# A change to a kernel

A Trainium2 kernel in raw Bass for eight cores. Each change is traced through the code before it is run; then its result is given, and at the end why.

## The inputs

From the reference program:

~~~python
D_MODEL = 2048
BATCH = 1
SEQ = 8192
DEPTH = 1
N_SUB = 3
D_FF = 5632
POOL_WINDOWS = (2, 4, 8, 16)
POOL_GROUPS = len(POOL_WINDOWS)
POOL_GROUP_W = D_MODEL // 8
POOL_W = POOL_GROUPS * POOL_GROUP_W
HEAD_DIM = 64
N_HEADS = 16
N_KV_HEADS = 2
GQA_GROUP = N_HEADS // N_KV_HEADS
WINDOW = 128
BLK = 128
NUM_BUCKETS = 32
MAX_EXACT = NUM_BUCKETS // 2
REL_MAX_DIST = 128
EPS = 1e-6
NEG_INF = -1e30
IN_SPLITS = (POOL_W, N_HEADS * HEAD_DIM, N_KV_HEADS * HEAD_DIM, N_KV_HEADS * HEAD_DIM, D_MODEL, D_MODEL)
IN_W = sum(IN_SPLITS)
def setup_inputs(seed: int = 0) -> dict:
    key = jax.random.key(seed)
    ks = jax.random.split(key, 24)
    L = DEPTH
    def dense(k, shape, fan_in):
        return jax.random.normal(k, shape, jnp.float32) * (fan_in ** -0.5)
    def gain(k, shape, s=0.05):
        return 1.0 + s * jax.random.normal(k, shape, jnp.float32)
    return {
        "x": jax.random.normal(ks[0], (BATCH, SEQ, D_MODEL), jnp.float32),
        "c": jax.random.normal(ks[1], (BATCH, D_MODEL), jnp.float32),
        "w_ada": dense(ks[2], (L, D_MODEL, 3 * N_SUB * D_MODEL), D_MODEL),
        "b_ada": 0.02 * jax.random.normal(ks[3], (L, 3 * N_SUB * D_MODEL), jnp.float32),
        "g_ffn1": gain(ks[4], (L, D_MODEL)),
        "w_ffn1_gu": dense(ks[5], (L, D_MODEL, 2 * D_FF), D_MODEL),
        "w_ffn1_down": dense(ks[6], (L, D_FF, D_MODEL), D_FF),
        "g_mix": gain(ks[7], (L, D_MODEL)),
        "w_in": dense(ks[8], (L, D_MODEL, IN_W), D_MODEL),
        "pool_mix": dense(ks[9], (L, POOL_GROUPS, POOL_GROUP_W, POOL_GROUP_W), POOL_GROUP_W),
        "pool_scale": gain(ks[10], (L, POOL_W), 0.1),
        "w_pool_up": dense(ks[11], (L, POOL_W, D_MODEL), POOL_W),
        "q_gain": gain(ks[12], (L, HEAD_DIM)),
        "k_gain": gain(ks[13], (L, HEAD_DIM)),
        "sinks": jax.random.normal(ks[14], (L, N_HEADS), jnp.float32),
        "rel_bias": 0.5 * jax.random.normal(ks[15], (NUM_BUCKETS, N_HEADS), jnp.float32),
        "w_attn_up": dense(ks[16], (L, N_HEADS * HEAD_DIM, D_MODEL), N_HEADS * HEAD_DIM),
        "w_o": dense(ks[17], (L, D_MODEL, D_MODEL), D_MODEL),
        "g_ffn2": gain(ks[18], (L, D_MODEL)),
        "w_ffn2_gu": dense(ks[19], (L, D_MODEL, 2 * D_FF), D_MODEL),
        "w_ffn2_down": dense(ks[20], (L, D_FF, D_MODEL), D_FF),
    }
~~~

## The kernel

This version passes the check below. Parts that the changes do not touch are left out, as marked.

~~~python
import contextlib
import numpy as np
import concourse.bass as bass
import concourse.mybir as mybir
from concourse.bass_utils import run_bass_kernel_spmd
F32 = mybir.dt.float32
BF16 = mybir.dt.bfloat16
AF = mybir.ActivationFunctionType
ALU = mybir.AluOpType
D = 2048
NCH = 16
DFF = 5632
NJ = DFF // 128
NG = NJ // 2
TT = 1152
TO = 1024
HALO = 128
EPS = 1e-6
TB1 = [(0, 384), (384, 768), (768, 1152)]
TB2 = [(128, 640), (640, 1152)]
NORM1 = [(0, 384), (384, 768), (768, 1152)]
NORM2 = [(128, 640), (640, 1152), (0, 128)]
SLOT = 4096
NSLOT = 6
NBASE = 4
NCORES = 8
MASKV = -100.0
WINS = (2, 4, 8, 16)
# ... lines 29 to 40 left out
    def up(self, name, key, by=1):
        self.count[name] = self.count.get(name, 0) + by
        self.value[name, key] = self.count[name]
        return self.sems[name], by
    def at(self, name, key):
        if self.dry:
            return None, 1
        return self.sems[name], self.value[name, key]
    def bank(self, key, b=None):
        if b is None:
            b = self.turn
            self.turn = (b + 1) % 7
        before = self.held.get(b)
        self.held[b] = key
        self.held[key] = b
        return b, before
    def empties(self, key, name, at):
        self.emptied[key] = (name, at)
    def empty(self, key):
        return self.at(*self.emptied.get(key, (None, None)))
# ... lines 61 to 70 left out
    slot, before, after, last, phase, n = {}, {}, {}, {}, "f1", 0
# ... lines 72 to 86 left out
    for what, tag in events:
# ... lines 88 to 94 left out
def build_program():
    nc = bass.Bass("TRN2", target_bir_lowering=False)
    def din(name, shape):
        return nc.dram_tensor(name, list(shape), F32, kind="ExternalInput").ap()
    xT_d = din("xT", (D, TT))
    par_d = din("par", (128, 219))
    cpar_d = din("cpar", (128, 65))
    bias_d = din("bias_tab", (128, 4096))
    sink_d = din("sink_tab", (128, 1024))
    w_ada = din("w_ada", (D, 9 * D))
    w_gu = {"f1": din("w_ffn1_gu", (D, 2 * DFF))}
    w_dn = {"f1": din("w_ffn1_down", (DFF, D))}
    w_in = din("w_in", (D, 6400))
    pmix = din("pool_mix", (4, 256, 256))
    wpu = din("w_pool_up", (1024, D))
    wau = din("w_attn_up", (1024, D))
    w_o = din("w_o", (D, D))
    w_gu["f2"] = din("w_ffn2_gu", (D, 2 * DFF))
    w_dn["f2"] = din("w_ffn2_down", (DFF, D))
    yT_d = nc.dram_tensor("yT", [D, TO], F32, kind="ExternalOutput").ap()
    place = [16512]
    def sb(name, shape, dt, at=None):
        size = int(np.prod(shape[1:])) * (4 if dt == F32 else 2)
        if at is None:
            at = place[0]
            place[0] += (size + 31) // 32 * 32
        return nc.alloc_sbuf_tensor_at(name, list(shape), dt, offset=at).ap()
    xT = sb("xT_s", (128, NCH, TT), F32)
    hT = sb("hT", (128, NCH, TT), BF16)
    ring = [sb(f"ring{i}", (128, SLOT), BF16) for i in range(NBASE)]
# ... lines 125 to 128 left out
    sc = sb("sc", (128, 16), BF16)
# ... lines 130 to 148 left out
    PT = [[[sb(f"PT{b}{p}{k}", (128, 512), BF16) for k in range(2)] for p in range(2)] for b in range(2)]
# ... lines 150 to 156 left out
    merged = [[sb(f"merged{i}{j}", (128, TO), BF16) for j in range(2)] for i in range(2)]
# ... lines 158 to 171 left out
    sga_t = [tmpA[:, 0:512], tmpA[:, 512:1024]]
    gt_t = [tmpB[:, 0:512], tmpB[:, 512:1024]]
    xw_t = [tmpC[:, 0:512], tmpC[:, 512:1024]]
    def kview(w):
        return w.rearrange("(kc p) n -> p kc n", p=128)
    def cols(s):
        return s[:, 0:4096].rearrange("p (a b) -> p a b", a=16)
    def rows(s):
        return s[:, 0:4096].rearrange("p (a b) -> p a b", a=2)
    def loads_of(tag, s):
        kind = tag[0]
        if kind == "ada":
            c0 = tag[1] * D + tag[2] * 256
            return [(cols(s), kview(w_ada)[:, :, c0:c0 + 256])]
        if kind in ("f1", "f2"):
            _, part, gi = tag
            if part == "d":
                return [(rows(s), w_dn[kind].rearrange("(j p) n -> p j n", p=128)[:, 2 * gi:2 * gi + 2, :])]
            c0 = gi * 256 + (DFF if part == "u" else 0)
            return [(cols(s), kview(w_gu[kind])[:, :, c0:c0 + 256])]
        if kind == "q":
            c0 = 1024 + tag[1] * 256
            return [(cols(s), kview(w_in)[:, :, c0:c0 + 256])]
        if kind == "k":
            return [(cols(s)[:, :, v * 128 + h * 64:v * 128 + h * 64 + 64],
                     kview(w_in)[:, :, 2048 + v * 64:2048 + v * 64 + 64]) for v in range(2) for h in range(2)]
        if kind == "v":
            return [(s[:, 0:2048].rearrange("p (a b) -> p a b", a=16), kview(w_in)[:, :, 2176:2304])]
        if kind == "u":
            return [(cols(s), kview(w_in)[:, :, tag[1] * 256:(tag[1] + 1) * 256])]
        if kind == "pm":
            return [(s[:, 0:512].rearrange("p (a b) -> p a b", a=2), pmix[tag[1]].rearrange("(k p) n -> p k n", p=128))]
        if kind in ("ga", "gb"):
            c0 = (2304 if kind == "ga" else 4352) + tag[1] * 256
            return [(cols(s), kview(w_in)[:, :, c0:c0 + 256])]
        if kind == "up":
            return [(s[:, 2048 * i:2048 * i + 2048].rearrange("p (a b) -> p a b", a=8),
                     kview(w)[:, :, tag[1] * 256:(tag[1] + 1) * 256]) for i, w in enumerate((wpu, wau))]
        assert kind == "wo"
        return [(rows(s), w_o.rearrange("(j p) n -> p j n", p=128)[:, 2 * tag[1]:2 * tag[1] + 2, :])]
    K = Counts()
    up, at = K.up, K.at
    ring_slot, ring_before, ring_after = {}, {}, {}
# ... lines 215 to 217 left out
        for gi in range(NG + 2):
# ... lines 219 to 223 left out
    def ffn_step(gi, tbs):
        gus = [("gu", gi, jj, tb) for jj in range(2) for tb in range(len(tbs))] if gi < NG else []
        dns = [("dn", gi - 2, m, tb) for m in range(NCH) for tb in range(len(tbs))] if gi >= 2 else []
        per = -(-len(dns) // max(1, len(gus)))
        for i, u in enumerate(gus):
            yield u
            yield from dns[i * per:(i + 1) * per]
        yield from dns[len(gus) * per:]
    def by_pool(f, gi, m):
        return gi >= NG - 2 and m % 3 == 2
    def x_key(f, gi, m, tb):
        return "xp" if by_pool(f, gi, m) else "xd"
# ... lines 236 to 239 left out
    H_BY = ["act" if c % 3 in (0, 1) else "dve" for c in range(NCH)]
    T_BY = ["dve" if c % 3 == 0 else "pool" for c in range(NCH)]
    S_T = {"dve": "nt_d", "pool": "nt_p"}
    S_H = {"act": "h_a", "dve": "h_d"}
    S_SQ = {"act": "sq_a", "dve": "sq_d", "pool": "sq_p"}
    def pe(e):
        def take(tag):
            K.pops.append(("pop", tag))
            s = ring_slot.get(tag, 0)
            e.wait_ge(*at(f"slot{s}", tag))
            return ring[s]
        def give(tag, name, key):
            K.pops.append(("rel", tag))
            K.release[tag] = (name, key)
        def ada(i, cb):
            t = cols(take(("ada", i, cb)))
            if cb == 0:
                _, before = K.bank(("ada", i), 7)
                if before is None:
                    e.wait_ge(*at("sc", 0))
                else:
                    e.wait_ge(*K.empty(before))
            for mm in range(2):
                ch = cb * 2 + mm
                for kc in range(16):
                    o = e.matmul(banks[7][:, ch:ch + 1], t[:, kc, mm * 128:(mm + 1) * 128], sc[:, kc:kc + 1],
                                 start=kc == 0, stop=kc == 15)
                o.then_inc(*up("ada", (i, cb, mm)))
            give(("ada", i, cb), "ada", (i, cb, 1))
        def stats(k, tbs):
            first = k == 0
            for by in ("act",) if first else ("act", "dve", "pool"):
                e.wait_ge(*at(S_SQ[by], (k, max(c for c in range(NCH) if sq_by(c, first) == by))))
            if first:
                e.wait_ge(*at("const", 0))
# ... lines 275 to 280 left out
        def h_ready(k, b0):
            e.wait_ge(*at("h_a", (k, b0, 15)))
            e.wait_ge(*at("h_d", (k, b0, 14)))
        def ffn(f, k, tbs, norm, hook):
            seen = set()
            tiles = {}
            for gi in range(NG + 2):
                for u, g, a, tb in ffn_step(gi, tbs):
                    b0, b1 = tbs[tb]
                    n = b1 - b0
                    if u == "gu":
                        jj = a
                        for part in "gu":
                            if (part, g) not in tiles:
                                tiles[part, g] = cols(take((f, part, g)))
                            if tb not in seen:
                                seen.add(tb)
                                h_ready(k, b0)
                            key = (f, part, g, jj, tb)
                            b, before = K.bank(key)
                            if before is not None:
                                e.wait_ge(*K.empty(before))
                            for kc in range(16):
                                o = e.matmul(banks[b][:, 0:n], tiles[part, g][:, kc, jj * 128:(jj + 1) * 128], hT[:, kc, b0:b1],
                                             start=kc == 0, stop=kc == 15)
                            o.then_inc(*up("gu", key))
                    else:
                        m = a
                        if ("d", g) not in tiles:
                            tiles["d", g] = rows(take((f, "d", g)))
                        if m == 0:
                            e.wait_ge(*at("act", (f, g, 1, tb)))
                        key = (f, "d", g, m, tb)
                        b, before = K.bank(key)
                        e.wait_ge(*K.empty(before))
                        for jj in range(2):
                            o = e.matmul(banks[b][:, 0:n], tiles["d", g][:, jj, m * 128:(m + 1) * 128], act[g % 3][jj][:, b0:b1],
                                         start=jj == 0, stop=jj == 1)
                        o.then_inc(*up("dn", key))
                if gi < NG:
                    for part in "gu":
                        give((f, part, gi), "gu", (f, part, gi, 1, len(tbs) - 1))
                if gi >= 2:
                    give((f, "d", gi - 2), "dn", (f, "d", gi - 2, 15, len(tbs) - 1))
                for i, cb in hook[gi]:
                    ada(i, cb)
        def qk_norm(unit):
            name, c, tb, pss, n, i = unit
            key = ("ss", name, c, tb)
            b, before = K.bank(key)
            e.wait_ge(*K.empty(before))
            e.wait_ge(*at("q_sq", (name, c, tb)))
            e.matmul(banks[b][:, 0:n], bones, sq2[i][:, 0:n], start=True, stop=True).then_inc(*up("ss", (name, c, tb)))
        def project(t, cc, name, c, tb, b0, b1):
            key = (name, c, tb)
            b, before = K.bank(key)
            if before is not None:
                e.wait_ge(*K.empty(before))
            for kc in range(16):
                o = e.matmul(banks[b][:, 0:b1 - b0], t[:, kc, cc * 128:(cc + 1) * 128], hT[:, kc, b0:b1],
                             start=kc == 0, stop=kc == 15)
            o.then_inc(*up("proj", key))
        for cb in range(8):
            ada(0, cb)
        stats(0, TB1)
        for cb in range(8):
# ... lines 347 to 350 left out
        for (b0, _) in NORM2:
            h_ready(1, b0)
        pend, n_unit = None, 0
        for qp in range(4):
            t = cols(take(("q", qp)))
            for cc in range(2):
                for tb, (b0, b1) in enumerate(TB2):
                    c = 2 * qp + cc
                    project(t, cc, "q", c, tb, b0, b1)
                    if pend:
                        qk_norm(pend)
                    pend = ("q", c, tb, 0, b1 - b0, n_unit % 2)
                    n_unit += 1
            give(("q", qp), "proj", ("q", 2 * qp + 1, 1))
        t = cols(take(("k",)))
        for v in range(2):
            for tb, (b0, b1) in enumerate(TB1):
                project(t, v, "k", v, tb, b0, b1)
                qk_norm(pend)
                pend = ("k", v, tb, 0, b1 - b0, n_unit % 2)
                n_unit += 1
        give(("k",), "proj", ("k", 1, 2))
        qk_norm(pend)
        t = take(("v",))[:, 0:2048].rearrange("p (a b) -> p a b", a=16)
        for b4 in range(3):
            b, before = K.bank(("v", b4))
            e.wait_ge(*K.empty(before))
            for bb in range(4 if b4 < 2 else 1):
                t9 = b4 * 4 + bb
                for kc in range(16):
                    o = e.matmul(banks[b][:, bb * 128:(bb + 1) * 128], hT[:, kc, t9 * 128:(t9 + 1) * 128], t[:, kc, :],
                                 start=kc == 0, stop=kc == 15)
            o.then_inc(*up("proj", ("v", b4)))
        give(("v",), "proj", ("v", 2))
        def scores(v, n):
            for p in range(2):
                for kb in range(2):
# ... lines 388 to 394 left out
        def weighted(v, n):
            bo, before = K.bank(("o", v, n))
            e.wait_ge(*K.empty(before))
            bd, before = K.bank(("dd", v, n))
            e.wait_ge(*K.empty(before))
            pt = PT[(8 * v + n) % 2]
            e.wait_ge(*at("pt_d", (v, n)))
            e.wait_ge(*at("pt_p", (v, n, 1)))
            for p in range(2):
                for kb in range(2):
                    e.matmul(banks[bo][p * 64:(p + 1) * 64, :], vS[:, n + kb, v * 64:(v + 1) * 64], pt[p][kb],
                             start=kb == 0, stop=kb == 1, tile_position=(0, p * 64))
                for kb in range(2):
                    o = e.matmul(banks[bd][p * 64:(p + 1) * 64, :], ones[:, 0:64], pt[p][kb],
                                 start=kb == 0, stop=kb == 1, tile_position=(0, p * 64))
            o.then_inc(*up("ov", (v, n)))
# ... lines 411 to 418 left out
                    weighted(v, n - 1)
            weighted(v, 7)
        for g in range(4):
            t = cols(take(("u", g)))
            tp = take(("pm", g))[:, 0:512].rearrange("p (a b) -> p a b", a=2)
            for cc in range(2):
                for tb, (b0, b1) in enumerate(TB1):
                    project(t, cc, "u", 2 * g + cc, tb, b0, b1)
                ada(7, 2 * g + cc)
            e.wait_ge(*at("pooled", 2 * g + 1))
            for cc2 in range(2):
                for tb in range(2):
# ... lines 431 to 433 left out
                    for cc in range(2):
                        o = e.matmul(banks[b], tp[:, cc, cc2 * 128:(cc2 + 1) * 128], pooled[cc][:, tb * 512:(tb + 1) * 512],
                                     start=cc == 0, stop=cc == 1)
                    o.then_inc(*up("proj", key))
            give(("u", g), "proj", ("u", 2 * g + 1, 2))
            give(("pm", g), "proj", ("pm", 2 * g + 1, 1))
        e.wait_ge(*at("mixed", (7, 1)))
        e.wait_ge(*at("attn", (1, 7)))
        def gates(mp):
            tga, tgb = cols(take(("ga", mp))), cols(take(("gb", mp)))
            s = take(("up", mp))
            tup = [s[:, 2048 * i:2048 * i + 2048].rearrange("p (a b) -> p a b", a=8) for i in range(2)]
            for mm in range(2):
                for tb, (b0, b1) in enumerate(TB2):
                    o0, o1 = b0 - HALO, b1 - HALO
                    for what in ("ga", "yp", "gb", "ya"):
                        key = (what, mp, mm, tb)
                        b, before = K.bank(key)
                        e.wait_ge(*K.empty(before))
                        w = slice(mm * 128, (mm + 1) * 128)
                        if what in ("ga", "gb"):
                            t = tga if what == "ga" else tgb
                            for kc in range(16):
                                o = e.matmul(banks[b], t[:, kc, w], hT[:, kc, b0:b1], start=kc == 0, stop=kc == 15)
                        else:
                            t, src = (tup[0], mixedT) if what == "yp" else (tup[1], qa)
                            for kc in range(8):
                                o = e.matmul(banks[b], t[:, kc, w], src[:, kc, o0:o1], start=kc == 0, stop=kc == 7)
                        o.then_inc(*up("gate", key))
            give(("ga", mp), "gate", ("ga", mp, 1, 1))
            give(("gb", mp), "gate", ("gb", mp, 1, 1))
            give(("up", mp), "gate", ("ya", mp, 1, 1))
        def output(mp):
            t = rows(take(("wo", mp)))
            for m in range(NCH):
                for tb in range(2):
                    if m == 0:
                        e.wait_ge(*at("merged", (mp, 1, tb)))
                    key = ("wo", mp, m, tb)
                    b, before = K.bank(key)
                    e.wait_ge(*K.empty(before))
                    for jj in range(2):
                        o = e.matmul(banks[b], t[:, jj, m * 128:(m + 1) * 128], merged[mp % 2][jj][:, tb * 512:(tb + 1) * 512],
                                     start=jj == 0, stop=jj == 1)
                    o.then_inc(*up("wo", key))
            give(("wo", mp), "wo", ("wo", mp, 15, 1))
        for mp in range(9):
            if mp < 8:
                gates(mp)
# ... lines 483 to 497 left out
    NORMS = [(0, 0, TT, TB1, NORM1), (1, 0, TT, TB1, NORM2), (2, HALO, TT, TB2, TB2)]
# ... lines 499 to 505 left out
    def all_rstd(e, k):
        e.wait_ge(*at("rs", (k, NORMS[k][3][-1][0])))
# ... lines 508 to 575 left out
        for i, (name, c, tb, n) in enumerate(units):
# ... lines 577 to 627 left out
        def gates(mp):
            for mm in range(2):
                for tb in range(2):
                    at_ = (mp, mm, tb)
                    for i, what in enumerate(("ga", "gb")):
                        b = K.held.get((what, *at_), 0)
                        e.wait_ge(*at("gate", (what, *at_)))
                        if at_ > (0, 0, 0):
                            n = 4 * mp + 2 * mm + tb - 1
                            e.wait_ge(*at("gm", (i, n // 4, n // 2 % 2, n % 2)))
                        e.activation(out=sga_t[i], in_=banks[b], func=AF.Sigmoid).then_inc(*up("sig", (what, *at_)))
                        K.empties((what, *at_), "sig", (what, *at_))
# ... lines 640 to 654 left out
        for mp in range(9):
# ... lines 656 to 660 left out
        ffn("f2", 2, TB2)
    def vector(e):
        def mods(i):
            e.wait_ge(*at("ada", (i, 7, 1)))
            o = e.tensor_tensor(out=mod[:, i * 16:(i + 1) * 16], in0=banks[7][:, 0:16], in1=bada[:, i * 16:(i + 1) * 16], op=ALU.add)
            k = i // 3
            if i % 3 == 0:
# ... lines 668 to 762 left out
        for i, (name, c, tb, b0, b1) in enumerate(units):
# ... lines 764 to 839 left out
        def gates(mp):
            for mm in range(2):
                for tb in range(2):
                    at_ = (mp, mm, tb)
                    for i, (y, s) in enumerate((("yp", "ga"), ("ya", "gb"))):
                        b = K.held.get((y, *at_), 0)
                        e.wait_ge(*at("sig", (s, *at_)))
                        e.wait_ge(*at("gate", (y, *at_)))
                        if i == 0 and at_ > (0, 0, 0):
                            n = 4 * mp + 2 * mm + tb - 1
                            e.wait_ge(*at("merged", (n // 4, n // 2 % 2, n % 2)))
                        e.tensor_tensor(out=gt_t[i], in0=sga_t[i], in1=banks[b], op=ALU.mult).then_inc(*up("gm", (i, *at_)))
                        K.empties((y, *at_), "gm", (i, *at_))
                    if mp >= 2 and mm == 0 and tb == 0:
                        e.wait_ge(*at("wo", ("wo", mp - 2, 15, 1)))
                    e.wait_ge(*at("gm", (1, *at_)))
                    e.tensor_tensor(out=merged[mp % 2][mm][:, tb * 512:(tb + 1) * 512], in0=gt_t[0], in1=gt_t[1],
                                    op=ALU.add).then_inc(*up("merged", at_))
# ... lines 858 to 870 left out
        for mp in range(9):
# ... lines 872 to 884 left out
    def gpsimd(e):
        def load(event):
            for tag in ring_after.get(event, ()):
                s = ring_slot[tag]
                if ring_before[tag] is not None:
                    e.wait_ge(*at(*K.release[ring_before[tag]]))
                    e.wait_ge(*at(f"slot{s}", ring_before[tag]))
                if event == ("phase", "f2") and s >= NBASE:
                    e.wait_ge(*at("gate", ("ya", 7, 1, 1)))
                    e.wait_ge(*at("wo", ("wo", 7, 15, 1)))
                for dst, src in loads_of(tag, ring[s]):
                    e.dma_start(out=dst, in_=src).then_inc(*up(f"slot{s}", tag, 16))
        def norm(k):
            _, t0, t1, tbs, blocks = NORMS[k]
            if k:
                h_free(e, k)
                for c in range(NCH):
                    if sq_by(c, False) == "pool":
                        x_ready(e, k, c)
                        e.tensor_tensor(out=hT[:, c, t0:t1], in0=xT[:, c, t0:t1], in1=xT[:, c, t0:t1],
                                        op=ALU.mult).then_inc(*up("sq_p", (k, c)))
            if k == 0:
                for cb in range(8):
                    load(("rel", ("ada", 1, cb)))
            all_rstd(e, k)
            for bi, (b0, b1) in enumerate(blocks):
                for c in range(NCH):
                    if T_BY[c] == "pool":
                        t_free(e, k, blocks, bi, c)
                        x_ready(e, k, c)
                        e.tensor_tensor(out=nrm_t[c % 4][:, 0:b1 - b0], in0=xT[:, c, b0:b1], in1=rstd_of(b0, b1),
                                        op=ALU.mult).then_inc(*up("nt_p", (k, b0, c)))
        def ffn(f, tbs, hook):
            for gi in range(NG + 2):
                for u, g, a, tb in ffn_step(gi, tbs):
                    if u == "dn" and by_pool(f, g, a):
                        b0, b1 = tbs[tb]
                        e.wait_ge(*at("xo", (f, "d", g, a, tb)))
                        e.wait_ge(*at(x_key(f, g - 1, a, tb), (f, g - 1, a, tb)))
                        e.tensor_tensor(out=xT[:, a, b0:b1], in0=xT[:, a, b0:b1], in1=xo[(a // 3 + tb) % 2][:, 0:b1 - b0],
                                        op=ALU.add).then_inc(*up("xp", (f, g, a, tb)))
                if gi < NG:
                    load(("rel", (f, "g", gi)))
                    load(("rel", (f, "u", gi)))
                if gi >= 2:
                    load(("rel", (f, "d", gi - 2)))
                for i, cb in hook[gi]:
                    load(("rel", ("ada", i, cb)))
        load(("begin", 0))
        for cb in range(8):
            load(("rel", ("ada", 0, cb)))
        norm(0)
        ffn("f1", TB1, ADA1)
        load(("phase", "mix"))
        norm(1)
        for qp in range(4):
            load(("rel", ("q", qp)))
        load(("rel", ("k",)))
        load(("rel", ("v",)))
        for v in range(2):
            for n in range(8):
                buf = (8 * v + n) % 2
# ... lines 947 to 953 left out
                    e.tensor_tensor(out=PT[buf][p][1], in0=e_t[1], in1=ebias[:, (2 + p) * 512:(3 + p) * 512],
                                    op=ALU.mult).then_inc(*up("pt_p", (v, n, p)))
                if n % 2 == 0:
                    load(("rel", ("ada", 6, v * 4 + n // 2)))
        for g in range(4):
            for cc in range(2):
                load(("rel", ("ada", 7, 2 * g + cc)))
            load(("rel", ("u", g)))
            load(("rel", ("pm", g)))
        for mp in range(9):
            if mp < 8:
                for kind in ("ga", "gb", "up"):
                    load(("rel", (kind, mp)))
                load(("rel", ("ada", 8, mp)))
            if mp >= 1:
                for m in range(2, NCH, 3):
                    for tb, (b0, b1) in enumerate(TB2):
                        key = ("wo", mp - 1, m, tb)
                        e.wait_ge(*at("xo", key))
                        if mp >= 2:
                            e.wait_ge(*at("xp", ("wo", mp - 2, m, tb)))
                        e.tensor_tensor(out=xT[:, m, b0:b1], in0=xT[:, m, b0:b1], in1=xw_t[tb],
                                        op=ALU.add).then_inc(*up("xp", key))
                load(("rel", ("wo", mp - 1)))
        load(("phase", "f2"))
        norm(2)
        ffn("f2", TB2, [[]] * (NG + 2))
    def sync(e):
# ... lines 982 to 985 left out
        for m in range(NCH):
            for tb in range(3):
                if by_pool("f1", NG - 1, m):
                    e.wait_ge(*at("xp", ("f1", NG - 1, m, tb)))
        e.wait_ge(*at("dn", ("f1", "d", NG - 1, 15, 2)))
        e.dma_start(out=esink, in_=sink_d).then_inc(*up("lds", 0, 16))
        for v in range(2):
            if v:
                e.wait_ge(*at("pt_d", (0, 7, 1)))
# ... lines 995 to 997 left out
        for m in range(NCH):
            e.wait_ge(*at(x_key("f2", NG - 1, m, 0), ("f2", NG - 1, m, 0)))
            e.wait_ge(*at(x_key(*last[m]), last[m]))
            e.dma_start(out=yT_d[m * 128:(m + 1) * 128, :], in_=xT[:, m, HALO:TT]).then_inc(*up("st", m, 16))
        e.wait_ge(*at("st", NCH - 1))
    names = ["ada", "stat", "gu", "dn", "proj", "ss", "score", "ov", "gate", "wo",
             "sc", "sq_a", "rt", "h_a", "sg", "xo", "es", "q_sq", "qr", "v_s", "eb", "ex", "u_s", "mixed", "sig",
# ... lines 1005 to 1007 left out
    with contextlib.ExitStack() as es:
        banks = [es.enter_context(nc.psum_tensor(f"ps{i}", [128, 512], F32)) for i in range(8)]
        banks = [b.ap() for b in banks]
        K.sems = {n: es.enter_context(nc.semaphore("s_" + n)) for n in names}
# ... lines 1012 to 1034 left out
def _host_layout(inputs):
# ... lines 1036 to 1044 left out
    par[:, 216] = np.tile(f(inputs["q_gain"])[0], 2)
    par[:, 217] = np.tile(f(inputs["k_gain"])[0], 2)
# ... lines 1047 to 1064 left out
                    bq = rb[bucket[:, kb * 128:(kb + 1) * 128], h]
                    bq = np.where(ok[:, kb * 128:(kb + 1) * 128], bq, np.float32(MASKV))
                    bias_tab[:, kvh, kb, p, c_, :] = bq.T
    shared = {
        "par": par,
        "bias_tab": np.ascontiguousarray(bias_tab.reshape(128, 4096)),
        "sink_tab": np.ascontiguousarray(sink_tab.reshape(128, 1024)),
        "w_ada": f(inputs["w_ada"])[0],
        "w_ffn1_gu": f(inputs["w_ffn1_gu"])[0],
        "w_ffn1_down": f(inputs["w_ffn1_down"])[0],
        "w_in": f(inputs["w_in"])[0],
        "pool_mix": f(inputs["pool_mix"])[0],
        "w_pool_up": f(inputs["w_pool_up"])[0],
        "w_attn_up": f(inputs["w_attn_up"])[0],
        "w_o": f(inputs["w_o"])[0],
        "w_ffn2_gu": f(inputs["w_ffn2_gu"])[0],
        "w_ffn2_down": f(inputs["w_ffn2_down"])[0],
    }
    in_maps = []
    for core in range(NCORES):
        t0 = core * TO
        xt = np.zeros((D, TT), np.float32)
# ... lines 1087 to 1101 left out
_NC_CACHE = {}
# ... lines 1103 to 1112 left out
~~~

## The check

Each version is built for the chip and then run in the instruction-level simulator with its race detector on. The run must end, and the outputs must be finite and agree with the reference within bounds. A version can fail by a data race, a semaphore race, a deadlock, NaN or inf, wrong values, a read of memory that it has not written, or a refusal by the build. The simulator fills memory that was never written with NaN and refuses most reads of bytes that still belong to an earlier tile.

## Change 1, to the kernel above

~~~diff
--- before.py
+++ after.py
@@ -20,9 +20,9 @@
 TB2 = [(128, 640), (640, 1152)]
 NORM1 = [(0, 384), (384, 768), (768, 1152)]
 NORM2 = [(128, 640), (640, 1152), (0, 128)]
-SLOT = 4096
-NSLOT = 6
-NBASE = 4
+SLOT = 2048
+NSLOT = 12
+NBASE = 8
 NCORES = 8
 MASKV = -100.0
 WINS = (2, 4, 8, 16)
@@ -101,16 +101,17 @@
     cpar_d = din("cpar", (128, 65))
     bias_d = din("bias_tab", (128, 4096))
     sink_d = din("sink_tab", (128, 1024))
-    w_ada = din("w_ada", (D, 9 * D))
-    w_gu = {"f1": din("w_ffn1_gu", (D, 2 * DFF))}
-    w_dn = {"f1": din("w_ffn1_down", (DFF, D))}
-    w_in = din("w_in", (D, 6400))
-    pmix = din("pool_mix", (4, 256, 256))
-    wpu = din("w_pool_up", (1024, D))
-    wau = din("w_attn_up", (1024, D))
-    w_o = din("w_o", (D, D))
-    w_gu["f2"] = din("w_ffn2_gu", (D, 2 * DFF))
-    w_dn["f2"] = din("w_ffn2_down", (DFF, D))
+    w_ada = din("w_ada", (9 * NCH, 128, SLOT))
+    w_gu = {f: din(f"w_{f}_gu", (2 * NJ, 128, SLOT)) for f in ("f1", "f2")}
+    w_dn = {f: din(f"w_{f}_down", (NJ, 128, SLOT)) for f in ("f1", "f2")}
+    w_q = din("w_q", (8, 128, SLOT))
+    w_k = din("w_k", (2, 128, SLOT))
+    w_v = din("w_v", (1, 128, SLOT))
+    w_u = din("w_u", (8, 128, SLOT))
+    w_g = {"ga": din("w_ga", (NCH, 128, SLOT)), "gb": din("w_gb", (NCH, 128, SLOT))}
+    pmix = din("pool_mix", (4, 128, 512))
+    w_up = din("w_up", (NCH, 128, SLOT))
+    w_o = din("w_o", (NCH, 128, SLOT))
     yT_d = nc.dram_tensor("yT", [D, TO], F32, kind="ExternalOutput").ap()
     place = [16512]
     def sb(name, shape, dt, at=None):
@@ -172,43 +173,21 @@
     sga_t = [tmpA[:, 0:512], tmpA[:, 512:1024]]
     gt_t = [tmpB[:, 0:512], tmpB[:, 512:1024]]
     xw_t = [tmpC[:, 0:512], tmpC[:, 512:1024]]
-    def kview(w):
-        return w.rearrange("(kc p) n -> p kc n", p=128)
     def cols(s):
-        return s[:, 0:4096].rearrange("p (a b) -> p a b", a=16)
-    def rows(s):
-        return s[:, 0:4096].rearrange("p (a b) -> p a b", a=2)
-    def loads_of(tag, s):
+        return s.rearrange("p (a b) -> p a b", a=16)
+    def load_of(tag):
         kind = tag[0]
         if kind == "ada":
-            c0 = tag[1] * D + tag[2] * 256
-            return [(cols(s), kview(w_ada)[:, :, c0:c0 + 256])]
+            return w_ada[tag[1] * NCH + tag[2]]
         if kind in ("f1", "f2"):
-            _, part, gi = tag
-            if part == "d":
-                return [(rows(s), w_dn[kind].rearrange("(j p) n -> p j n", p=128)[:, 2 * gi:2 * gi + 2, :])]
-            c0 = gi * 256 + (DFF if part == "u" else 0)
-            return [(cols(s), kview(w_gu[kind])[:, :, c0:c0 + 256])]
-        if kind == "q":
-            c0 = 1024 + tag[1] * 256
-            return [(cols(s), kview(w_in)[:, :, c0:c0 + 256])]
-        if kind == "k":
-            return [(cols(s)[:, :, v * 128 + h * 64:v * 128 + h * 64 + 64],
-                     kview(w_in)[:, :, 2048 + v * 64:2048 + v * 64 + 64]) for v in range(2) for h in range(2)]
-        if kind == "v":
-            return [(s[:, 0:2048].rearrange("p (a b) -> p a b", a=16), kview(w_in)[:, :, 2176:2304])]
-        if kind == "u":
-            return [(cols(s), kview(w_in)[:, :, tag[1] * 256:(tag[1] + 1) * 256])]
+            if tag[1] == "d":
+                return w_dn[kind][tag[2]]
+            return w_gu[kind][2 * tag[2] + (tag[1] == "u")]
+        if kind in ("ga", "gb"):
+            return w_g[kind][tag[1]]
         if kind == "pm":
-            return [(s[:, 0:512].rearrange("p (a b) -> p a b", a=2), pmix[tag[1]].rearrange("(k p) n -> p k n", p=128))]
-        if kind in ("ga", "gb"):
-            c0 = (2304 if kind == "ga" else 4352) + tag[1] * 256
-            return [(cols(s), kview(w_in)[:, :, c0:c0 + 256])]
-        if kind == "up":
-            return [(s[:, 2048 * i:2048 * i + 2048].rearrange("p (a b) -> p a b", a=8),
-                     kview(w)[:, :, tag[1] * 256:(tag[1] + 1) * 256]) for i, w in enumerate((wpu, wau))]
-        assert kind == "wo"
-        return [(rows(s), w_o.rearrange("(j p) n -> p j n", p=128)[:, 2 * tag[1]:2 * tag[1] + 2, :])]
+            return pmix[tag[1]]
+        return {"q": w_q, "k": w_k, "v": w_v, "u": w_u, "up": w_up, "wo": w_o}[kind][tag[1]]
     K = Counts()
     up, at = K.up, K.at
     ring_slot, ring_before, ring_after = {}, {}, {}
@@ -252,7 +231,6 @@
             K.pops.append(("rel", tag))
             K.release[tag] = (name, key)
         def ada(i, cb):
-            t = cols(take(("ada", i, cb)))
             if cb == 0:
                 _, before = K.bank(("ada", i), 7)
                 if before is None:
@@ -261,11 +239,12 @@
                     e.wait_ge(*K.empty(before))
             for mm in range(2):
                 ch = cb * 2 + mm
+                t = cols(take(("ada", i, ch)))
                 for kc in range(16):
-                    o = e.matmul(banks[7][:, ch:ch + 1], t[:, kc, mm * 128:(mm + 1) * 128], sc[:, kc:kc + 1],
+                    o = e.matmul(banks[7][:, ch:ch + 1], t[:, kc, :], sc[:, kc:kc + 1],
                                  start=kc == 0, stop=kc == 15)
-                o.then_inc(*up("ada", (i, cb, mm)))
-            give(("ada", i, cb), "ada", (i, cb, 1))
+                o.then_inc(*up("ada", (i, ch)))
+                give(("ada", i, ch), "ada", (i, ch))
         def stats(k, tbs):
             first = k == 0
             for by in ("act",) if first else ("act", "dve", "pool"):
@@ -290,9 +269,10 @@
                     n = b1 - b0
                     if u == "gu":
                         jj = a
+                        j = 2 * g + jj
                         for part in "gu":
-                            if (part, g) not in tiles:
-                                tiles[part, g] = cols(take((f, part, g)))
+                            if tb == 0:
+                                tiles[part, j] = cols(take((f, part, j)))
                             if tb not in seen:
                                 seen.add(tb)
                                 h_ready(k, b0)
@@ -301,27 +281,28 @@
                             if before is not None:
                                 e.wait_ge(*K.empty(before))
                             for kc in range(16):
-                                o = e.matmul(banks[b][:, 0:n], tiles[part, g][:, kc, jj * 128:(jj + 1) * 128], hT[:, kc, b0:b1],
+                                o = e.matmul(banks[b][:, 0:n], tiles[part, j][:, kc, :], hT[:, kc, b0:b1],
                                              start=kc == 0, stop=kc == 15)
                             o.then_inc(*up("gu", key))
+                            if tb == len(tbs) - 1:
+                                give((f, part, j), "gu", key)
                     else:
                         m = a
-                        if ("d", g) not in tiles:
-                            tiles["d", g] = rows(take((f, "d", g)))
+                        if m == 0 and tb == 0:
+                            for jj in range(2):
+                                tiles["d", 2 * g + jj] = take((f, "d", 2 * g + jj))
                         if m == 0:
                             e.wait_ge(*at("act", (f, g, 1, tb)))
                         key = (f, "d", g, m, tb)
                         b, before = K.bank(key)
                         e.wait_ge(*K.empty(before))
                         for jj in range(2):
-                            o = e.matmul(banks[b][:, 0:n], tiles["d", g][:, jj, m * 128:(m + 1) * 128], act[g % 3][jj][:, b0:b1],
+                            o = e.matmul(banks[b][:, 0:n], tiles["d", 2 * g + jj][:, m * 128:(m + 1) * 128], act[g % 3][jj][:, b0:b1],
                                          start=jj == 0, stop=jj == 1)
                         o.then_inc(*up("dn", key))
-                if gi < NG:
-                    for part in "gu":
-                        give((f, part, gi), "gu", (f, part, gi, 1, len(tbs) - 1))
                 if gi >= 2:
-                    give((f, "d", gi - 2), "dn", (f, "d", gi - 2, 15, len(tbs) - 1))
+                    for jj in range(2):
+                        give((f, "d", 2 * gi - 4 + jj), "dn", (f, "d", gi - 2, 15, len(tbs) - 1))
                 for i, cb in hook[gi]:
                     ada(i, cb)
         def qk_norm(unit):
@@ -331,13 +312,13 @@
             e.wait_ge(*K.empty(before))
             e.wait_ge(*at("q_sq", (name, c, tb)))
             e.matmul(banks[b][:, 0:n], bones, sq2[i][:, 0:n], start=True, stop=True).then_inc(*up("ss", (name, c, tb)))
-        def project(t, cc, name, c, tb, b0, b1):
+        def project(t, name, c, tb, b0, b1):
             key = (name, c, tb)
             b, before = K.bank(key)
             if before is not None:
                 e.wait_ge(*K.empty(before))
             for kc in range(16):
-                o = e.matmul(banks[b][:, 0:b1 - b0], t[:, kc, cc * 128:(cc + 1) * 128], hT[:, kc, b0:b1],
+                o = e.matmul(banks[b][:, 0:b1 - b0], t[:, kc, :], hT[:, kc, b0:b1],
                              start=kc == 0, stop=kc == 15)
             o.then_inc(*up("proj", key))
         for cb in range(8):
@@ -351,27 +332,25 @@
         for (b0, _) in NORM2:
             h_ready(1, b0)
         pend, n_unit = None, 0
-        for qp in range(4):
-            t = cols(take(("q", qp)))
-            for cc in range(2):
-                for tb, (b0, b1) in enumerate(TB2):
-                    c = 2 * qp + cc
-                    project(t, cc, "q", c, tb, b0, b1)
-                    if pend:
-                        qk_norm(pend)
-                    pend = ("q", c, tb, 0, b1 - b0, n_unit % 2)
-                    n_unit += 1
-            give(("q", qp), "proj", ("q", 2 * qp + 1, 1))
-        t = cols(take(("k",)))
+        for c in range(8):
+            t = cols(take(("q", c)))
+            for tb, (b0, b1) in enumerate(TB2):
+                project(t, "q", c, tb, b0, b1)
+                if pend:
+                    qk_norm(pend)
+                pend = ("q", c, tb, 0, b1 - b0, n_unit % 2)
+                n_unit += 1
+            give(("q", c), "proj", ("q", c, 1))
         for v in range(2):
+            t = cols(take(("k", v)))
             for tb, (b0, b1) in enumerate(TB1):
-                project(t, v, "k", v, tb, b0, b1)
+                project(t, "k", v, tb, b0, b1)
                 qk_norm(pend)
                 pend = ("k", v, tb, 0, b1 - b0, n_unit % 2)
                 n_unit += 1
-        give(("k",), "proj", ("k", 1, 2))
+            give(("k", v), "proj", ("k", v, 2))
         qk_norm(pend)
-        t = take(("v",))[:, 0:2048].rearrange("p (a b) -> p a b", a=16)
+        t = cols(take(("v", 0)))
         for b4 in range(3):
             b, before = K.bank(("v", b4))
             e.wait_ge(*K.empty(before))
@@ -381,7 +360,7 @@
                     o = e.matmul(banks[b][:, bb * 128:(bb + 1) * 128], hT[:, kc, t9 * 128:(t9 + 1) * 128], t[:, kc, :],
                                  start=kc == 0, stop=kc == 15)
             o.then_inc(*up("proj", ("v", b4)))
-        give(("v",), "proj", ("v", 2))
+        give(("v", 0), "proj", ("v", 2))
         def scores(v, n):
             for p in range(2):
                 for kb in range(2):
@@ -419,12 +398,13 @@
                     weighted(v, n - 1)
             weighted(v, 7)
         for g in range(4):
-            t = cols(take(("u", g)))
+            for cc in range(2):
+                t = cols(take(("u", 2 * g + cc)))
+                for tb, (b0, b1) in enumerate(TB1):
+                    project(t, "u", 2 * g + cc, tb, b0, b1)
+                give(("u", 2 * g + cc), "proj", ("u", 2 * g + cc, 2))
+                ada(7, 2 * g + cc)
             tp = take(("pm", g))[:, 0:512].rearrange("p (a b) -> p a b", a=2)
-            for cc in range(2):
-                for tb, (b0, b1) in enumerate(TB1):
-                    project(t, cc, "u", 2 * g + cc, tb, b0, b1)
-                ada(7, 2 * g + cc)
             e.wait_ge(*at("pooled", 2 * g + 1))
             for cc2 in range(2):
                 for tb in range(2):
@@ -435,36 +415,37 @@
                         o = e.matmul(banks[b], tp[:, cc, cc2 * 128:(cc2 + 1) * 128], pooled[cc][:, tb * 512:(tb + 1) * 512],
                                      start=cc == 0, stop=cc == 1)
                     o.then_inc(*up("proj", key))
-            give(("u", g), "proj", ("u", 2 * g + 1, 2))
             give(("pm", g), "proj", ("pm", 2 * g + 1, 1))
         e.wait_ge(*at("mixed", (7, 1)))
         e.wait_ge(*at("attn", (1, 7)))
         def gates(mp):
-            tga, tgb = cols(take(("ga", mp))), cols(take(("gb", mp)))
-            s = take(("up", mp))
-            tup = [s[:, 2048 * i:2048 * i + 2048].rearrange("p (a b) -> p a b", a=8) for i in range(2)]
             for mm in range(2):
+                m = 2 * mp + mm
+                tga = cols(take(("ga", m)))
                 for tb, (b0, b1) in enumerate(TB2):
                     o0, o1 = b0 - HALO, b1 - HALO
                     for what in ("ga", "yp", "gb", "ya"):
                         key = (what, mp, mm, tb)
                         b, before = K.bank(key)
                         e.wait_ge(*K.empty(before))
-                        w = slice(mm * 128, (mm + 1) * 128)
+                        if tb == 0 and what == "yp":
+                            s = take(("up", m))
+                            tup = [s[:, 1024 * i:1024 * i + 1024].rearrange("p (a b) -> p a b", a=8) for i in range(2)]
+                        if tb == 0 and what == "gb":
+                            tgb = cols(take(("gb", m)))
                         if what in ("ga", "gb"):
                             t = tga if what == "ga" else tgb
                             for kc in range(16):
-                                o = e.matmul(banks[b], t[:, kc, w], hT[:, kc, b0:b1], start=kc == 0, stop=kc == 15)
+                                o = e.matmul(banks[b], t[:, kc, :], hT[:, kc, b0:b1], start=kc == 0, stop=kc == 15)
                         else:
                             t, src = (tup[0], mixedT) if what == "yp" else (tup[1], qa)
                             for kc in range(8):
-                                o = e.matmul(banks[b], t[:, kc, w], src[:, kc, o0:o1], start=kc == 0, stop=kc == 7)
+                                o = e.matmul(banks[b], t[:, kc, :], src[:, kc, o0:o1], start=kc == 0, stop=kc == 7)
                         o.then_inc(*up("gate", key))
-            give(("ga", mp), "gate", ("ga", mp, 1, 1))
-            give(("gb", mp), "gate", ("gb", mp, 1, 1))
-            give(("up", mp), "gate", ("ya", mp, 1, 1))
+                for kind, what in (("ga", "ga"), ("gb", "gb"), ("up", "ya")):
+                    give((kind, m), "gate", (what, mp, mm, 1))
         def output(mp):
-            t = rows(take(("wo", mp)))
+            t = [take(("wo", 2 * mp + jj)) for jj in range(2)]
             for m in range(NCH):
                 for tb in range(2):
                     if m == 0:
@@ -473,10 +454,11 @@
                     b, before = K.bank(key)
                     e.wait_ge(*K.empty(before))
                     for jj in range(2):
-                        o = e.matmul(banks[b], t[:, jj, m * 128:(m + 1) * 128], merged[mp % 2][jj][:, tb * 512:(tb + 1) * 512],
+                        o = e.matmul(banks[b], t[jj][:, m * 128:(m + 1) * 128], merged[mp % 2][jj][:, tb * 512:(tb + 1) * 512],
                                      start=jj == 0, stop=jj == 1)
                     o.then_inc(*up("wo", key))
-            give(("wo", mp), "wo", ("wo", mp, 15, 1))
+            for jj in range(2):
+                give(("wo", 2 * mp + jj), "wo", ("wo", mp, 15, 1))
         for mp in range(9):
             if mp < 8:
                 gates(mp)
@@ -661,7 +643,7 @@
         ffn("f2", 2, TB2)
     def vector(e):
         def mods(i):
-            e.wait_ge(*at("ada", (i, 7, 1)))
+            e.wait_ge(*at("ada", (i, 15)))
             o = e.tensor_tensor(out=mod[:, i * 16:(i + 1) * 16], in0=banks[7][:, 0:16], in1=bada[:, i * 16:(i + 1) * 16], op=ALU.add)
             k = i // 3
             if i % 3 == 0:
@@ -892,8 +874,11 @@
                 if event == ("phase", "f2") and s >= NBASE:
                     e.wait_ge(*at("gate", ("ya", 7, 1, 1)))
                     e.wait_ge(*at("wo", ("wo", 7, 15, 1)))
-                for dst, src in loads_of(tag, ring[s]):
-                    e.dma_start(out=dst, in_=src).then_inc(*up(f"slot{s}", tag, 16))
+                src = load_of(tag)
+                e.dma_start(out=ring[s][:, 0:src.shape[1]], in_=src).then_inc(*up(f"slot{s}", tag, 16))
+        def load_ada(i, cb):
+            load(("rel", ("ada", i, 2 * cb)))
+            load(("rel", ("ada", i, 2 * cb + 1)))
         def norm(k):
             _, t0, t1, tbs, blocks = NORMS[k]
             if k:
@@ -905,7 +890,7 @@
                                         op=ALU.mult).then_inc(*up("sq_p", (k, c)))
             if k == 0:
                 for cb in range(8):
-                    load(("rel", ("ada", 1, cb)))
+                    load_ada(1, cb)
             all_rstd(e, k)
             for bi, (b0, b1) in enumerate(blocks):
                 for c in range(NCH):
@@ -917,30 +902,32 @@
         def ffn(f, tbs, hook):
             for gi in range(NG + 2):
                 for u, g, a, tb in ffn_step(gi, tbs):
+                    if u == "gu" and tb == len(tbs) - 1:
+                        load(("rel", (f, "g", 2 * g + a)))
+                        load(("rel", (f, "u", 2 * g + a)))
                     if u == "dn" and by_pool(f, g, a):
                         b0, b1 = tbs[tb]
                         e.wait_ge(*at("xo", (f, "d", g, a, tb)))
                         e.wait_ge(*at(x_key(f, g - 1, a, tb), (f, g - 1, a, tb)))
                         e.tensor_tensor(out=xT[:, a, b0:b1], in0=xT[:, a, b0:b1], in1=xo[(a // 3 + tb) % 2][:, 0:b1 - b0],
                                         op=ALU.add).then_inc(*up("xp", (f, g, a, tb)))
-                if gi < NG:
-                    load(("rel", (f, "g", gi)))
-                    load(("rel", (f, "u", gi)))
                 if gi >= 2:
-                    load(("rel", (f, "d", gi - 2)))
+                    for jj in range(2):
+                        load(("rel", (f, "d", 2 * gi - 4 + jj)))
                 for i, cb in hook[gi]:
-                    load(("rel", ("ada", i, cb)))
+                    load_ada(i, cb)
         load(("begin", 0))
         for cb in range(8):
-            load(("rel", ("ada", 0, cb)))
+            load_ada(0, cb)
         norm(0)
         ffn("f1", TB1, ADA1)
         load(("phase", "mix"))
         norm(1)
-        for qp in range(4):
-            load(("rel", ("q", qp)))
-        load(("rel", ("k",)))
-        load(("rel", ("v",)))
+        for c in range(8):
+            load(("rel", ("q", c)))
+        for v in range(2):
+            load(("rel", ("k", v)))
+        load(("rel", ("v", 0)))
         for v in range(2):
             for n in range(8):
                 buf = (8 * v + n) % 2
@@ -954,17 +941,18 @@
                     e.tensor_tensor(out=PT[buf][p][1], in0=e_t[1], in1=ebias[:, (2 + p) * 512:(3 + p) * 512],
                                     op=ALU.mult).then_inc(*up("pt_p", (v, n, p)))
                 if n % 2 == 0:
-                    load(("rel", ("ada", 6, v * 4 + n // 2)))
+                    load_ada(6, v * 4 + n // 2)
         for g in range(4):
             for cc in range(2):
-                load(("rel", ("ada", 7, 2 * g + cc)))
-            load(("rel", ("u", g)))
+                load(("rel", ("u", 2 * g + cc)))
+                load_ada(7, 2 * g + cc)
             load(("rel", ("pm", g)))
         for mp in range(9):
             if mp < 8:
-                for kind in ("ga", "gb", "up"):
-                    load(("rel", (kind, mp)))
-                load(("rel", ("ada", 8, mp)))
+                for mm in range(2):
+                    for kind in ("ga", "gb", "up"):
+                        load(("rel", (kind, 2 * mp + mm)))
+                load_ada(8, mp)
             if mp >= 1:
                 for m in range(2, NCH, 3):
                     for tb, (b0, b1) in enumerate(TB2):
@@ -974,7 +962,8 @@
                             e.wait_ge(*at("xp", ("wo", mp - 2, m, tb)))
                         e.tensor_tensor(out=xT[:, m, b0:b1], in0=xT[:, m, b0:b1], in1=xw_t[tb],
                                         op=ALU.add).then_inc(*up("xp", key))
-                load(("rel", ("wo", mp - 1)))
+                for jj in range(2):
+                    load(("rel", ("wo", 2 * mp - 2 + jj)))
         load(("phase", "f2"))
         norm(2)
         ffn("f2", TB2, [[]] * (NG + 2))
@@ -988,6 +977,7 @@
                 if by_pool("f1", NG - 1, m):
                     e.wait_ge(*at("xp", ("f1", NG - 1, m, tb)))
         e.wait_ge(*at("dn", ("f1", "d", NG - 1, 15, 2)))
+        e.wait_ge(*at("ada", (5, 15)))
         e.dma_start(out=esink, in_=sink_d).then_inc(*up("lds", 0, 16))
         for v in range(2):
             if v:
@@ -1065,21 +1055,29 @@
                     bq = rb[bucket[:, kb * 128:(kb + 1) * 128], h]
                     bq = np.where(ok[:, kb * 128:(kb + 1) * 128], bq, np.float32(MASKV))
                     bias_tab[:, kvh, kb, p, c_, :] = bq.T
+    w_in = f(inputs["w_in"])[0]
+    def col_tiles(w):
+        k, n = w.shape
+        return np.ascontiguousarray(w.reshape(k // 128, 128, n // 128, 128).transpose(2, 1, 0, 3).reshape(n // 128, 128, k))
     shared = {
         "par": par,
         "bias_tab": np.ascontiguousarray(bias_tab.reshape(128, 4096)),
         "sink_tab": np.ascontiguousarray(sink_tab.reshape(128, 1024)),
-        "w_ada": f(inputs["w_ada"])[0],
-        "w_ffn1_gu": f(inputs["w_ffn1_gu"])[0],
-        "w_ffn1_down": f(inputs["w_ffn1_down"])[0],
-        "w_in": f(inputs["w_in"])[0],
-        "pool_mix": f(inputs["pool_mix"])[0],
-        "w_pool_up": f(inputs["w_pool_up"])[0],
-        "w_attn_up": f(inputs["w_attn_up"])[0],
-        "w_o": f(inputs["w_o"])[0],
-        "w_ffn2_gu": f(inputs["w_ffn2_gu"])[0],
-        "w_ffn2_down": f(inputs["w_ffn2_down"])[0],
+        "w_ada": col_tiles(f(inputs["w_ada"])[0]),
+        "w_q": col_tiles(w_in[:, 1024:2048]),
+        "w_k": col_tiles(np.concatenate([w_in[:, 2048 + 64 * (h // 2):2112 + 64 * (h // 2)] for h in range(4)], axis=1)),
+        "w_v": col_tiles(w_in[:, 2176:2304]),
+        "w_u": col_tiles(w_in[:, 0:1024]),
+        "w_ga": col_tiles(w_in[:, 2304:4352]),
+        "w_gb": col_tiles(w_in[:, 4352:6400]),
+        "pool_mix": np.ascontiguousarray(f(inputs["pool_mix"])[0].reshape(4, 2, 128, 256).transpose(0, 2, 1, 3).reshape(4, 128, 512)),
+        "w_up": np.concatenate([col_tiles(f(inputs["w_pool_up"])[0]), col_tiles(f(inputs["w_attn_up"])[0])], axis=2),
+        "w_o": f(inputs["w_o"])[0].reshape(NCH, 128, D),
     }
+    for i in (1, 2):
+        gu = col_tiles(f(inputs[f"w_ffn{i}_gu"])[0]).reshape(2, NJ, 128, SLOT)
+        shared[f"w_f{i}_gu"] = np.ascontiguousarray(gu.transpose(1, 0, 2, 3).reshape(2 * NJ, 128, SLOT))
+        shared[f"w_f{i}_down"] = f(inputs[f"w_ffn{i}_down"])[0].reshape(NJ, 128, D)
     in_maps = []
     for core in range(NCORES):
         t0 = core * TO
~~~

### Trace

1. Hunks in order.
 - Constants: `SLOT` 4096→2048, `NSLOT` 6→12, `NBASE` 4→8.
 - DRAM inputs become pre-tiled `(tiles, 128, SLOT)` tensors; `pool_mix` becomes `(4, 128, 512)`.
 - `loads_of` becomes `load_of`, one source per tag; `cols` spans the whole slot.
 - PE `ada`, `ffn`, `project`, q/k/v, u/pm, `gates` and `output` take tiles from half-size slots; the `ada` semaphore key becomes `(i, ch)`.
 - Vector `mods` waits on `(i, 15)`.
 - gpsimd issues one DMA per tag, through `load`, `load_ada` and new release positions.
 - sync gains a wait on `("ada", (5, 15))` before the `esink` load.
 - The host builds the tiled arrays, most of them with `col_tiles`.

2. Space. A slot is 2048 × 2 = 4096 bytes. Base slots: 8 × 4096 = 32768, formerly 4 × 8192 = 32768. Extra slots: 4 × 4096 = 16384, formerly 2 × 8192. Where the extras are placed is in left-out lines (125 to 171). The printed numbers keep both totals equal, so there is no growth.

3. Host layout, column tiles. `w.reshape(k//128, 128, n//128, 128).transpose(2, 1, 0, 3)` gives [tile, p, kc, col]. Element (t, p, kc*128+c) is w[kc*128+p, t*128+c]. The old view was `"(kc p) n -> p kc n"`, the same row split. `cols` splits 2048 into a=16, b=128, so `t[:, kc, :]` is the old `t[:, kc, mm*128:(mm+1)*128]`. For w_ada, 18432/128 = 144 = 9 × 16 tiles and the index `tag[1]*NCH + tag[2]` ends at 8*16+15 = 143.

4. Gate/up tiles. 2·DFF/128 = 88 tiles, reshaped to (2, 44, ...) and transposed to (44, 2, ...), so flat index 2j is gate tile j and 2j+1 is up tile j. `w_gu[kind][2 * tag[2] + (tag[1] == "u")]` matches, with j = 2g+jj from 0 to 43. Down: `reshape(NJ, 128, D)` puts row j*128+p at [j, p], which PE slices at `m*128` columns, equal to the old `"(j p) n -> p j n"`. w_o has the same form with 16 tiles.

5. The remaining layouts.
 - Keys: h = 0..3 concatenates columns 2048, 2048, 2112, 2112, each 64 wide, so tile v holds head v twice, as the old four DMAs did.
 - Values: 2176:2304, one tile. Queries: 1024:2048, 8 tiles. u: 0:1024, 8 tiles. Gates: 2304:4352 and 4352:6400, 16 tiles each.
 - `w_up`: two (16, 128, 1024) arrays joined on axis 2; PE reads `1024*i` with a=8, so i=0 is pool and i=1 attention.
 - pool_mix: (4, 2, 128, 256) transposed to (4, 128, 2, 256), matching the a=2 view of 512 columns.
 - Names: `w_f1_gu` and `w_f1_down` occur on both sides; `w_in` disappears from both.

6. The DMA. `e.dma_start(out=ring[s][:, 0:src.shape[1]], in_=src)` has shapes [128, 2048] and [128, 2048], or [128, 512] for pm. It casts fp32 to bf16 and is issued from gpsimd; the Trainium skill's DMA page ties casts to that software path. One load adds 16 to its slot semaphore. A second load into a slot waits on the previous tag's release and previous slot value, so two loads never share a semaphore in flight.

7. PE ffn, first trip: gi=0, units (jj=0, tb=0..2). At tb=0 it takes ("f1","g",0), then "u"; at tb=2 it gives g right after g's chain, then u. The release value is `key` = (f, part, g, jj, tb), registered by `up("gu", key)` on the line before. jj=1 does the same with j=1. gpsimd's loop over the same `ffn_step` loads at `tb == len(tbs) - 1`: g of 2g+a, then u. Middle trip gi=2: the first gu unit is followed by dn (g=0, m=0, tb=0), which takes d0 and d1; both are given after the loop. gpsimd loads d `2*gi-4+jj` = 0, 1 there too. Last trip gi=23: only dn, with d42 and d43.

8. Could gpsimd wait for a release that PE reaches only after a load gpsimd has yet to issue? PE release order per gi is g, u, g, u, d, d, ada pairs; gpsimd's is identical. PE holds at most two gu tiles, two d tiles and one ada tile, 5 of 12 slots. The pool's xT additions occur for g ≥ 20, thus gi ≥ 22, where no gu tiles remain, and they wait on results of d tiles already taken. No cycle forms from the printed order.

9. Mix phase, 8 slots.
 - q: c = 0..7, take and give per c, and gpsimd follows; k by v; then `("v", 0)`.
 - u: PE does u(2g), ada 7 ch pair, u(2g+1), ada pair, pm; gpsimd has u, `load_ada`, u, `load_ada`, pm.
 - gates: PE takes ga, up, gb for m=2mp+mm and gives ga, gb, up; gpsimd loads on ga, gb, up for mm=0, then mm=1, then ada 8. Three tiles are held at most.
 - output: two tiles taken, given after m=15. gpsimd waits `xo` for wo mp-1 after handling every earlier release, so wo's tiles were already requested within the window. The exact placement inside `output`'s caller is left out (483 to 497), but mp-1 is the only index fitting the gpsimd loop to 8.
 `tgb` and `tup` are set at tb=0 before their first use in the same mm.

10. `ada` renaming. PE increments `up("ada", (i, ch))`, ch = 0..15, once each: still 16 per i. `mods` waits (i, 15), the last. Bank 7 is still gated at cb == 0 by `K.empty(before)`; each column's chain finishes before the next `start`, so a clear of the bank's bits breaks no open group.

11. Do f1's extra slots collide with mix data? With twelve slots the last ada tiles after `dn` (g=21) can sit in slots 8 to 11, which the old `dn` wait would not cover. The diff adds `e.wait_ge(*at("ada", (5, 15)))` before `esink`. ada 6, 7 and 8 are visibly in the mix phase, so 5 is the last of f1, though `ada_hook` is left out. The skill states that matmuls complete in program order, so this wait covers all earlier PE ring reads, whose own slot waits cover the DMA writes. The bias loads follow on the same issuing engine. Beyond the `dn` wait ahead of it, the wait needs only gpsimd loads and `mods`, neither waiting on `esink`: no hang.

12. Return to f2. For `s >= NBASE` the load waits on `("ya", 7, 1, 1)` and `("wo", 7, 15, 1)`; both keys still exist. Slots 8 to 11 lie beyond the mix ring, and the test uses the constant, so all four are guarded. gpsimd reaches this after every wo release.

13. Weighing. Layouts agree index by index, release order matches between PE and gpsimd, and space is unchanged. The riskiest access is the `esink` DMA over bytes of an extra slot still read by the last ada tiles; the added `("ada", (5, 15))` wait closes it. The remaining uncertainty is the unseen `plan_ring` and overlay addresses. The forecast is that the version will pass.

Verdict before the run: it passes the check (chance of passing: 84 in 100).

### Result

The version passed the check. It also gave the right result on a Trainium2 chip.

## Why change 1 passed

A near version failed with a data race:

~~~text
RaceCondition: Single-core race (core 0)
WRITE(esink_90) without proper synchronization with prior op READ(ring8_64) which is PE instruction #7902, but this WRITE is only synchronized with PE instructions through #7888. The current op is SDMA packets on HWDGE queue of SP (qSPDynamicHW) engines 0,1,2,3,4,5,6,7,8,9,10,11,12,13,14,15 (#18 on engine 0).
Prior Instruction I-9627 :  PE Matmult out=[dt.float32@ps7_set+14:[[512, 128], [1, 1]]] in=[dt.bfloat16@sc_57_set+13:[[16, 128], [1, 1]], dt.bfloat16@ring8_64_set+1664:[[2048, 128], [1, 128]]] start_tensor_calc=False stop_tensor_calc=False tile_size=(128, 128) tile_position=(0, 0) 
[cut]
~~~

From that version to this one:

~~~diff
--- before.py
+++ after.py
@@ -978,4 +978,5 @@
                     e.wait_ge(*at("xp", ("f1", NG - 1, m, tb)))
         e.wait_ge(*at("dn", ("f1", "d", NG - 1, 15, 2)))
+        e.wait_ge(*at("ada", (5, 15)))
         e.dma_start(out=esink, in_=sink_d).then_inc(*up("lds", 0, 16))
         for v in range(2):
~~~

The easiest place to break was a write after f1 into bytes that an extra ring slot shares. `esink` is loaded on the sync queue, and the near version's last PE wait before that load was `at("dn", ("f1", "d", NG - 1, 15, 2))`.

PE's `ffn` runs `for i, cb in hook[gi]: ada(i, cb)` after the down matmuls of a trip, so that count says nothing about the ada matmuls behind it. The message shows this: the write is ordered only through PE #7888, while #7902 reads `ring8_64` at offset 1664 with `sc` column 13 into `ps7` column 14. That is ch 14, kc 13 (13 × 128 = 1664), and 7902 − 7888 = 14, its fourteenth matmul if #7888 is the last down matmul (likely).

The added `e.wait_ge(*at("ada", (5, 15)))` names the next and last chunk. It is incremented by that chunk's final matmul. The TensorE page of the Trainium skill says matmuls complete in program order, so the ch 14 reads are done too. The deciding rule, that a write must be ordered after the last read of the shared bytes, comes from the message. That the wait is on a later PE count comes from the code. The version also ran correctly on a chip.

The trace in hindsight. The forecast was right. Step 11 decided it: it named the extra slots, the too-early `dn` count and the added wait, and the near version's message confirms slot 8 and the ada reads after `dn`.

Step 8 overcounts in "two d tiles and one ada tile, 5 of 12 slots": `ada` runs after the gu and d tiles of that trip have been given, so PE holds at most four at once, and its deadlock conclusion stands.

Steps 8, 9, 11 and 12 leaned on left-out lines (`plan_ring`, `ada_hook`, the overlay addresses and the caller of `output`). The pass settles those doubts for this version in the simulator, and the chip run gave right values.

To carry over. When ring slots that share bytes with a later buffer are resized or recounted, list every reader of the extra slots in the engine's program order. Then check that the wait before the first overlaying write names a count at or after the last reader.
